# A change to a kernel

A Trainium2 kernel in raw Bass. Each change is traced through the code before it is run; then its result is given, and at the end why.

## The inputs

From the reference program:

~~~python
D_MODEL = 1024
BATCH = 1
SEQ = 512
DEPTH = 2
GRID_W = 64
CTX_LEN = 256
N_MIXERS = 4
F32 = jnp.float32
RMS_EPS = 1e-6
L2_EPS = 1e-6
ROPE_BASE = 10000.0
NA_HEADS = 16
NA_HEAD_DIM = D_MODEL // NA_HEADS
NA_WIN_ROWS = 8
NA_WIN_COLS = 16
GDN_HEADS = 8
GDN_HEAD_DIM = D_MODEL // GDN_HEADS
GDN_WIDTH = GDN_HEADS * GDN_HEAD_DIM
GDN_CONV = 3
GDN_CHUNK = 64
DIFF_HEADS = 8
DIFF_HEAD_DIM = D_MODEL // (2 * DIFF_HEADS)
DIFF_Q_BLOCK = 128
HY_ORDER = 2
HY_CONV = 3
HY_EMB_DIM = 33
HY_FILTER_WIDTH = 64
HY_MAX_DECAY = math.log(1e-2) / 0.3
HY_MIN_DECAY = math.log(1e-2) / 1.5
FFN_DIM = 2816
MOE_EXPERTS = 8
MOE_TOP_K = 2
MOE_FFN_DIM = 1408
kernel_name = 'hybrid_latent_diffusion_block'
~~~

The reference program's inputs, by name, type and shape:

~~~text
x: float32 [1, 512, 1024]
c: float32 [1, 1024]
ctx: float32 [1, 256, 1024]
c_ctx: float32 [1024]
ada_w: float32 [2, 1024, 6144]
ada_b: float32 [2, 6144]
norm_g: float32 [2, 2, 1024]
na_w_qkv: float32 [1024, 3072]
na_q_norm: float32 [64]
na_k_norm: float32 [64]
na_rpb: float32 [16, 15, 31]
na_w_o: float32 [1024, 1024]
gdn_w_qkv: float32 [1024, 3072]
gdn_conv: float32 [3, 3072]
gdn_w_gate: float32 [1024, 1024]
gdn_w_beta: float32 [2, 1024, 8]
gdn_w_decay: float32 [2, 1024, 8]
gdn_a_log: float32 [2, 8]
gdn_dt_bias: float32 [2, 8]
gdn_out_norm: float32 [128]
gdn_w_o: float32 [1024, 1024]
diff_w_qkv: float32 [1024, 3072]
diff_q_norm: float32 [64]
diff_k_norm: float32 [64]
diff_lambda: float32 [4, 64]
diff_out_norm: float32 [128]
diff_w_o: float32 [1024, 1024]
hy_w_in: float32 [1024, 3072]
hy_conv: float32 [3, 3072]
hy_filt_w1: float32 [33, 64]
hy_filt_b1: float32 [64]
hy_filt_freq: float32 [2, 64]
hy_filt_w2: float32 [64, 64]
hy_filt_b2: float32 [64]
hy_filt_w3: float32 [64, 4096]
hy_filt_b3: float32 [4096]
hy_skip: float32 [2, 1024]
hy_w_o: float32 [1024, 1024]
ffn_w_in: float32 [1, 1024, 5632]
ffn_w_out: float32 [1, 2816, 1024]
moe_router: float32 [1, 1024, 8]
moe_w_in: float32 [1, 8, 1024, 2816]
moe_w_out: float32 [1, 8, 1408, 1024]
~~~

## The kernel

This version passes the check below. Parts that the changes do not touch are left out, as marked.

~~~python
from contextlib import ExitStack
import numpy as np
import concourse.bass as bass
from concourse import mybir
F32 = mybir.dt.float32
U32 = mybir.dt.uint32
ALU = mybir.AluOpType
ACT = mybir.ActivationFunctionType
AX = mybir.AxisListType
P = 128
D = 1024
KD = D // P
CTX, LAT = 256, 512
TOK = CTX + LAT
GRID_R, GRID_C = 8, 64
BANK = 512
# ... lines 17 to 29 left out
WIN_SHIFT = (16, 8, 0)
# ... lines 31 to 36 left out
C_IDENT = 0
C_EPS = C_IDENT + P
# ... lines 39 to 58 left out
def constants():
# ... lines 60 to 63 left out
    c[:, C_IDENT:C_IDENT + P] = row == col
# ... lines 65 to 130 left out
def open_memory(nc, ctx, dram):
# ... lines 132 to 135 left out
    def sb(name, cols):
        return ctx.enter_context(nc.sbuf_tensor(name, [P, cols], F32))
# ... lines 138 to 141 left out
    m.const = sb("constants", C_ALL)
# ... lines 143 to 149 left out
    m.psum = [ctx.enter_context(nc.psum_tensor(f"bank{i}", [P, BANK], F32)) for i in range(8)]
    m.X = m.xt[:, :].rearrange("p (k t) -> p k t", k=KD)
    m.H = m.ht[:, :].rearrange("p (k t) -> p k t", k=KD)
# ... lines 153 to 157 left out
def const(m, at, cols=P):
    return m.const[:, at:at + cols]
def semaphores(m, phase, names):
    return [m.ctx.enter_context(m.nc.semaphore(f"{phase}_{n}")) for n in names.split()]
# ... lines 162 to 164 left out
BEGUN = 3
def modulation_scale(m, l, norm):
    g = m.small[:, S_NORM + (2 * l + norm) * KD:S_NORM + (2 * l + norm + 1) * KD]
    return m.nc.vector.scalar_tensor_tensor(out=m.MODA[:, l, norm], in0=m.MOD[:, l, 1 + 3 * norm], scalar=1.0,
                                            in1=g.unsqueeze(2).broadcast_to([P, KD, 2]), op0=ALU.add, op1=ALU.mult)
def load_and_norm(m, ahead):
# ... lines 171 to 175 left out
    m.norm_sems = semaphores(m, "norm", "summed root inverted spread scaled hidden")
    _, root, inverted, spread, scaled, hidden = m.norm_sems
    parts = [(CTX, TOK, 0), (0, CTX, 1)]
    m.norm_base = [0, 1, 1, 2, 2 * KD, 2 * KD]
    raw = cut(m, 0, 6 * D).rearrange("p (t d) -> p t d", t=6)
# ... lines 181 to 185 left out
    ident = const(m, C_IDENT)
    B = m.psum
# ... lines 188 to 190 left out
    with nc.Block() as block:
        @block.sync
        def _(sp):
            sp.dma_start(m.small[:, :], dram["small"]).then_inc(small_in, 16)
            sp.dma_start(m.const[:, 0:C_EARLY], dram["const"][:, 0:C_EARLY]).then_inc(small_in, 16)
            for t in range(6):
                src = dram["ctx"][0, t * P:(t + 1) * P, :] if t < 2 else lat[16 * (t - 2):16 * (t - 1)]
                sp.dma_start(raw[:, t, :], src).then_inc(tile_in[t], 16)
# ... lines 199 to 201 left out
            ahead(sp)
# ... lines 203 to 210 left out
        def _(pe):
            pe.wait_ge(small_in, 32)
            for n in range(12):
# ... lines 214 to 217 left out
                for k in range(4):
                    mm = nc.tensor.transpose(B[n % 4][:, k * P:(k + 1) * P],
                                             raw[:, n // 2, (4 * (n % 2) + k) * P:(4 * (n % 2) + k + 1) * P], ident)
                mm.then_inc(turned, 1)
            pe.wait_ge(inverted, 1)
            for bank, (t0, t1, _) in zip((B_LAT, B_CTX), parts):
                for t in range(t0 // P, t1 // P):
                    mm = nc.tensor.matmul(B[bank][:, t * P - t0:(t + 1) * P - t0], ss[:, t:t + 1].to_broadcast([P, P]), ident, start=True, stop=True)
# ... lines 226 to 242 left out
        def _(act):
            act.wait_ge(small_in, 32)
            nc.scalar.activation(sig, m.small[:, S_C:S_C + 2 * KD], ACT.Sigmoid).then_inc(silu_c, 1)
            for t in range(6):
                act.wait_ge(tile_in[t], 16)
                nc.scalar.activation(junk, raw[:, t, :], ACT.Square, accum_out=ss[:, t:t + 1]).then_inc(squared, 1)
                act.wait_ge(turned, 2 * t + 2)
                nc.scalar.copy(m.X[:, 4:8, t * P:(t + 1) * P], B[(2 * t + 1) % 4][:, :].rearrange("p (k t) -> p k t", k=4)).then_inc(odd_out, 1)
# ... lines 251 to 258 left out
            act.wait_ge(scaled, 2 * KD)
            for t0, t1, v in reversed(parts):
                for k in range(0, KD, 2):
                    nc.scalar.activation(m.H[:, k, t0:t1], m.H[:, k, t0:t1], ACT.Identity, bias=m.MOD[:, 0, 0, k, v:v + 1],
                                         scale=m.MODA[:, 0, 0, k, v:v + 1]).then_inc(hidden, 1)
        @block.vector
        def _(dve):
            dve.wait_ge(silu_c, 1)
            nc.vector.tensor_tensor(m.sc, sig, m.small[:, S_C:S_C + 2 * KD], ALU.mult).then_inc(silu_c, 1)
            for t in range(6):
                dve.wait_ge(turned, 2 * t + 1)
                nc.vector.tensor_copy(m.X[:, 0:4, t * P:(t + 1) * P], B[(2 * t) % 4][:, :].rearrange("p (k t) -> p k t", k=4)).then_inc(even_out, 1)
# ... lines 271 to 274 left out
            for k in range(KD):
                for b, (t0, t1, _) in enumerate(parts):
                    dve.wait_ge(spread, b + 1)
                    nc.vector.tensor_tensor(m.H[:, k, t0:t1], m.X[:, k, t0:t1], B[(B_LAT, B_CTX)[b]][:, 0:t1 - t0], ALU.mult).then_inc(scaled, 1)
# ... lines 279 to 285 left out
            dve.wait_ge(scaled, 2 * KD)
            for t0, t1, v in reversed(parts):
                for k in range(1, KD, 2):
                    nc.vector.tensor_scalar(m.H[:, k, t0:t1], m.H[:, k, t0:t1], m.MODA[:, 0, 0, k, v:v + 1], m.MOD[:, 0, 0, k, v:v + 1], ALU.mult,
                                            ALU.add).then_inc(hidden, 1)
def square_sums(m):
    if m.sq_sems is None:
        m.sq_sems = semaphores(m, "norm", "squared collected")
        m.sq_base = [0, 0]
    sems = m.sq_sems + m.sq_base
    m.sq_base = [m.sq_base[0] + KD, m.sq_base[1] + KD - 2]
    return sems
def collect_squares(m, pool, sems, e, first=0):
    squared, collected, squared_0, collected_0 = sems
    pool.wait_ge(squared, squared_0 + e + 1)
    if e > 1:
# ... lines 302 to 309 stand in the diff
        n = len(self.parts)
        m.norm_base = [b + u for b, u in zip(m.norm_base, (1, 2, 1, n, KD * n, KD * n))]
    def ready(self, k):
        return self.m.norm_sems[5], self.base[5] + (k + 1) * len(self.parts)
    def on_tensor(self, pe):
        m, nc = self.m, self.m.nc
        summed, _, inverted, spread, _, _ = m.norm_sems
        for t in range(TOK // P):
            for src in (m.sq_sum, m.sq):
                mm = nc.tensor.matmul(m.psum[0][:, t:t + 1], src[:, t * P:(t + 1) * P], const(m, C_MEAN, 1), start=(src is m.sq_sum),
                                      stop=(src is m.sq))
        mm.then_inc(summed, 1)
# ... lines 322 to 328 stand in the diff
        m, nc = self.m, self.m.nc
        summed, root, _, _, scaled, hidden = m.norm_sems
        tiles = slice(0, TOK // P)
        nc.scalar.activation(self.warm, const(m, C_EPS, 1), ACT.Sqrt).then_inc(root, 1)
        act.wait_ge(summed, self.base[0] + 1)
        nc.scalar.activation(self.rs[:, tiles], m.psum[0][:, tiles], ACT.Sqrt, bias=const(m, C_EPS, 1)).then_inc(root, 1)
        for k in range(KD):
            for b, (t0, t1, v) in enumerate(self.parts):
# ... lines 337 to 352 stand in the diff
    return cut(m, 19500 - 2 * BIAS_RUN, 2 * BIAS_RUN).rearrange("p (h n) -> p h n", h=2)
def load_attention_weights(m, sp, u, pair):
    wv = m.dram["na_w_qkv"].rearrange("(k p) (s n) -> p s k n", p=P, s=3)
    for s in range(3):
        sp.dma_start(attention_weights(m, u)[:, :, s * P:(s + 1) * P], wv[:, s, :, bass.ds(pair * P, P)]).then_inc(m.na_w_in[u], 16)
def load_attention_bias(m, sp, pair):
# ... lines 359 to 361 left out
def attention_ahead(m):
    m.na_w_in = semaphores(m, "na", "w_in0 w_in1")
    m.na_bias_in, = semaphores(m, "na", "bias_in")
    def ahead(sp):
# ... lines 366 to 368 left out
    return ahead
def neighbourhood_attention(m):
    nc, dram = m.nc, m.dram
    (projected, raw_out, v_out, squared, summed, root, inv, scaled, flipped, qk_ready, qk_gain, shifted, bias_ready, scored, biased, staged,
     maxed, exped, inverted, probs, turned, turned_out, weighted, out_copied, bias_used, ada_used, ada_out, ada_summed, mod_sum,
     ) = semaphores(
        m, "na", "projected raw_out v_out squared summed root inv scaled flipped qk_ready qk_gain shifted bias_ready scored biased staged "
# ... lines 376 to 397 left out
    S = area(4 * BANK).rearrange("p (s h n) -> p s h n", s=2, h=2)
# ... lines 399 to 401 left out
    ident = const(m, C_IDENT)
# ... lines 403 to 408 left out
    BATCHES = ((0, 4), (4, 6))
    NORM = {3: 0, 5: 1}
    ADA_SLABS = 2
# ... lines 412 to 416 left out
    def raw(t):
        c = (t // 4) * SLOT + 3 * KD * P + (t % 4) * 2 * P
        return m.ring[:, c:c + 2 * P]
# ... lines 420 to 429 left out
    with nc.Block() as block:
# ... lines 431 to 464 left out
        def _(pool):
            def square(t, pair):
# ... lines 467 to 469 left out
                nc.gpsimd.tensor_tensor(sq, raw(t), raw(t), ALU.mult).then_inc(squared, 1)
            def bias(n, u):
                h, var = divmod(n, 3)
                src = table[:, h, :].rearrange("p (c r) -> p c r", r=DR)
                last = 47 - WIN_SHIFT[var]
                src = src[:, last - 31:last + 1, 0:WIN_R][:, ::-1, ::-1]
# ... lines 476 to 497 left out
        def _(pe):
            pe.sem_inc(ada_used, 2 * ADA_SLABS)
            pe.sem_inc(weighted, N)
            def half_tile(n, pair, u):
# ... lines 502 to 504 left out
                for k in range(4 * (n % 2), 4 * (n % 2) + 4):
                    mm = nc.tensor.matmul(m.psum[6][:, 0:3 * P], m.H[:, k, t * P:(t + 1) * P], weights(u)[:, k, :],
# ... lines 507 to 509 left out
            def flip(g, pair):
                pe.wait_ge(scaled, pair * 2 + (g // 2 + 1))
                if g or not isinstance(pair, int) or pair:
                    pe.wait_ge(qk_ready, pair * 3 + g)
                for s in range(2):
                    for t in range(2):
                        mm = nc.tensor.transpose(m.psum[7][:, (2 * s + t) * P:(2 * s + t + 1) * P],
                                                 raw(2 * g + t)[:, s * P:(s + 1) * P], ident)
                mm.then_inc(flipped, 1)
            def scores(n, pair, u):
# ... lines 520 to 522 left out
                for h in range(2):
                    at_h = slice(64 * h, 64 * h + 64)
                    ctx_k = k_[at_h, u, 0:CTX]
                    if j < 4:
                        qs = q[at_h, u, CTX + j * P:CTX + (j + 1) * P]
                        keys = bass.AP(tensor=ctx_k.tensor, offset=ctx_k.offset, ap=[ctx_k.ap[0], [CTX + WIN_START[j], 2], [1, WIN]])
                        out = m.psum[h][:, :].rearrange("p (s n) -> p s n", s=2)
                    else:
                        qs, keys, out = q[at_h, u, (j - 4) * P:(j - 3) * P], ctx_k, m.psum[h][:, 0:CTX]
                    nc.tensor.matmul(out, qs, keys, start=True, stop=True).then_inc(scored, 1)
            def ada_products(i, u):
                for sl in range(ADA_SLABS):
                    s, per, upto, _ = ada_steps[u * ADA_SLABS + sl]
                    pe.wait_ge(ada_in[s], i * (16 * per) + 16 * upto)
                    for kk in range(2):
                        for j in range(4):
                            mm = nc.tensor.matmul(m.psum[7][32 * j:32 * j + 32, sl * WIN:(sl + 1) * WIN], m.sc32[:, 2 * j + kk, :],
                                                  ada_slab(s)[:, 2 * j + kk, :], start=(kk == 0), stop=(kk == 1), skip_group_check=True)
                    mm.then_inc(ada_used, 1)
            def begin_output(u0, u1):
                for x in range(u0, u1):
# ... lines 544 to 550 left out
                    mm = nc.tensor.matmul(m.psum[BEGUN_BANKS[g]][:, :], output_weights(m, g)[:, k, :], m.O[:, k, CTX:TOK], start=(k == 0),
# ... lines 552 to 555 left out
            for t in range(6):
                for n in (2 * t, 2 * t + 1):
                    if n:
                        half_tile(n, 0, 0)
                    else:
                        for k in range(4):
                            nc.tensor.matmul(m.psum[6][:, 0:3 * P], m.H[:, k, 0:P], weights(0)[:, k, :], start=(k == 0), stop=False)
# ... lines 563 to 566 left out
            def body(i, u, pair, more):
# ... lines 568 to 573 left out
                for n in range(N):
# ... lines 575 to 590 left out
                    for h in range(2):
                        pe.wait_ge(probs, (pair * N + n) * 2 + h + 1)
                        pe.wait_ge(turned_out, (pair * N + n) * 2 + h + 1)
                        for c in range(cols(n) // P):
                            mm = nc.tensor.transpose(m.psum[2 + h][:, c * P:(c + 1) * P], S[:, n % 2, h, c * P:(c + 1) * P], ident)
# ... lines 596 to 600 left out
                    if n == ADA_SUM_STEP:
                        pe.wait_ge(ada_out, pair + 1)
                        for g in range(2 * ADA_SLABS):
                            mm = nc.tensor.matmul(m.psum[5][:, CTX + 2 * g:CTX + 2 * g + 2], ada_rows[:, g * P:(g + 1) * P], const(m, C_FOUR, 2),
# ... lines 605 to 616 left out
                    if lat:
                        near, first = [(v[:, u], 2), (vs, 0), (vs, 1), (v[:, u], 4)][j]
                        vals += [(near, first), (near, first + 1)]
                    for c, (of, t) in enumerate(vals):
                        for h in range(2):
                            hd = slice(64 * h, 64 * h + 64)
                            out = m.psum[4][hd, j * P:(j + 1) * P] if lat else m.psum[5][hd, (j - 4) * P:(j - 3) * P]
# ... lines 624 to 628 left out
        def _(act):
            act.sem_inc(turned_out, 2)
            e64 = const(m, C_EPS + 1, 1)
            def take_raw(t, pair, u):
                act.wait_ge(projected, pair * 6 + (t + 1))
                nc.scalar.copy(raw(t), m.psum[6][:, 0:2 * P]).then_inc(raw_out, 1)
                nc.scalar.copy(v[:, u, t, :], m.psum[6][:, 2 * P:3 * P]).then_inc(v_out, 1)
            def take_root(batch, pair):
                t0, t1 = BATCHES[batch]
                act.wait_ge(summed, pair * 6 + t1)
                nc.scalar.activation(rstd[:, t0:t1], ss[:, t0:t1], ACT.Sqrt, bias=e64).then_inc(root, 1)
            def take_flipped(g, pair, u):
                act.wait_ge(flipped, pair * 3 + (g + 1))
                nc.scalar.activation(q[:, u, 2 * g * P:2 * (g + 1) * P], m.psum[7][:, 0:2 * P], ACT.Identity, scale=gain)
                nc.scalar.copy(k_[:, u, 2 * g * P:2 * (g + 1) * P], m.psum[7][:, 2 * P:4 * P]).then_inc(qk_ready, 1)
# ... lines 644 to 657 left out
            def body(i, u, pair, more):
                for n in range(N):
# ... lines 660 to 671 left out
                    for h in range(2):
                        act.wait_ge(turned, (pair * N + n) * 2 + h + 1)
                        act.wait_ge(weighted, pair * N + n + N)
                        nc.scalar.copy(PT[:, h, 0:cols(n)], m.psum[2 + h][:, 0:cols(n)]).then_inc(turned_out, 1)
                    if n == ADA_STEP:
                        act.wait_ge(ada_used, i * (2 * ADA_SLABS) + (2 * ADA_SLABS + (u + 1) * ADA_SLABS))
                        nc.scalar.copy(ada_rows, m.psum[7][:, :]).then_inc(ada_out, 1)
# ... lines 679 to 685 left out
        def _(dve):
# ... lines 687 to 690 left out
            def sums(t, pair):
                dve.wait_ge(squared, pair * 6 + (t + 1))
                nc.vector.tensor_reduce(ss[:, t], sq.rearrange("p (g n) -> p g n", g=4), AX.X, ALU.add).then_inc(summed, 1)
            def scale(batch, pair):
                t0, t1 = BATCHES[batch]
                dve.wait_ge(root, pair * 2 + (batch + 1))
                nc.vector.reciprocal(rstd[:, t0:t1], rstd[:, t0:t1]).then_inc(inv, 1)
# ... lines 698 to 701 left out
                op.then_inc(scaled, 1)
            def stage(n, pair, u):
# ... lines 704 to 708 left out
                for h in range(2):
# ... lines 710 to 713 left out
                    nc.vector.tensor_copy(S[:, n % 2, h, 0:CTX], m.psum[h][:, 0:CTX]).then_inc(staged, 1)
                for h in range(2):
# ... lines 716 to 719 left out
                    nc.vector.tensor_reduce(stats[:, b:b + 1], S[:, n % 2, h, 0:cols(n)], AX.X, ALU.max, negate=True).then_inc(maxed, 1)
# ... lines 721 to 734 left out
            def add_begun(g):
                dve.wait_ge(product, g + 1)
                nc.vector.scalar_tensor_tensor(out=m.X[:, g, CTX:TOK], in0=m.psum[BEGUN_BANKS[g]][:, :], scalar=m.MOD[:, 0, 2, g, 0:1],
                                               in1=m.X[:, g, CTX:TOK], op0=ALU.mult, op1=ALU.add).then_inc(added, 1)
            def body(i, u, pair, more):
                for n in range(N):
# ... lines 741 to 758 left out
                    if n == 3:
                        dve.wait_ge(weighted, pair * N + FIRST_LAT + N)
                        dve.wait_ge(ada_summed, pair + 1)
                        nc.vector.tensor_copy(m.O[:, bass.ds(pair, 1), 0:CTX], m.psum[5][:, 0:CTX].unsqueeze(1))
                        groups, first = 2 * ADA_SLABS, 2 * KD
                        b = m.small[:, bass.ds(pair * groups + (S_ADAB + first), groups)].unsqueeze(2).broadcast_to([P, groups, 2])
                        nc.vector.tensor_tensor(
                            m.mod[:, bass.ds(pair * (2 * groups) + 2 * first, 2 * groups)].rearrange("p (g v) -> p g v", v=2),
                            m.psum[5][:, CTX:CTX + 2 * groups].rearrange("p (g v) -> p g v", v=2), b, ALU.add).then_inc(mod_sum, 1)
# ... lines 768 to 772 left out
                nc.vector.tensor_copy(m.O[:, bass.ds(pair, 1), CTX:TOK], m.psum[4][:, :].unsqueeze(1)).then_inc(out_copied, 1)
# ... lines 774 to 781 left out
        before = n_slabs + same[at - 1] + 1 if at else same[-1] + 1
# ... lines 783 to 793 left out
def project_to_residual(m):
# ... lines 795 to 805 left out
    with nc.Block() as block:
        @block.scalar
        def _(act):
            for e, g in enumerate(ORDER):
# ... lines 810 to 812 left out
                nc.scalar.activation((m.sq if e else m.sq_sum)[:, :], m.X[:, g, :], ACT.Square).then_inc(squared, 1)
                if e == 3:
                    act.wait_ge(ada_product, 1)
                    nc.scalar.copy(ada_rows, m.psum[0][:, :]).then_inc(ada_copied, 1)
# ... lines 817 to 824 left out
        def _(pe):
            pe.wait_ge(w_in[0], 16 * BEGUN)
            for e, g in enumerate(ORDER):
# ... lines 828 to 834 left out
                for b, (t0, t1, _) in enumerate(parts):
                    first = KD - 1 if b == 0 and g < BEGUN else 0
                    for k in range(first, KD):
                        mm = nc.tensor.matmul(m.psum[2 * (g % 4) + b][:, 0:t1 - t0], output_weights(m, g)[:, k, :], m.O[:, k, t0:t1],
                                              start=(k == first), stop=(k == KD - 1))
                    mm.then_inc(product, 1)
                if e == 3:
                    pe.wait_ge(m.early_in, 16)
                    pe.wait_ge(added, added_0 + 2)
                    for kk in range(2):
                        for q in range(4):
                            mm = nc.tensor.matmul(m.psum[0][32 * q:32 * q + 32, :], m.sc32[:, 2 * q + kk, :], ada_slab[:, 2 * q + kk, :],
                                                  start=(kk == 0), stop=(kk == 1), skip_group_check=True)
                    mm.then_inc(ada_product, 1)
                if e == 4:
                    pe.wait_ge(ada_copied, 1)
                    for n in range(4):
                        mm = nc.tensor.matmul(m.psum[1][:, 2 * n:2 * n + 2], ada_rows[:, n * P:(n + 1) * P], const(m, C_FOUR, 2), start=True, stop=True)
                    mm.then_inc(ada_product, 1)
        @block.vector
        def _(dve):
            for e, g in enumerate(ORDER):
                for b, (t0, t1, v) in enumerate(parts):
                    dve.wait_ge(product, product_0 + e * 2 + b + 1)
                    nc.vector.scalar_tensor_tensor(out=m.X[:, g, t0:t1], in0=m.psum[2 * (g % 4) + b][:, 0:t1 - t0],
                                                   scalar=m.MOD[:, 0, 2, g, v:v + 1], in1=m.X[:, g, t0:t1],
                                                   op0=ALU.mult, op1=ALU.add).then_inc(added, 1)
                if e == 4:
                    dve.wait_ge(ada_product, 2)
                    b = m.small[:, S_ADAB + 48:S_ADAB + 52].unsqueeze(2).broadcast_to([P, ADA_EARLY, 2])
                    nc.vector.tensor_tensor(m.mod[:, 96:96 + 2 * ADA_EARLY].rearrange("p (g v) -> p g v", v=2),
                                            m.psum[1][:, 0:2 * ADA_EARLY].rearrange("p (g v) -> p g v", v=2), b, ALU.add).then_inc(mod_sum, 1)
# ... lines 867 to 872 left out
def swiglu_ahead(m):
    m.ffn_w_in = semaphores(m, "ffn", "w_in0 w_in1")
    def ahead(sp):
        for c in range(2):
            load_swiglu_chunk(m, sp, c, slice(c * P, (c + 1) * P))
    return ahead
def swiglu(m, pre, ahead):
    nc, dram = m.nc, m.dram
    FK = FFN // P
    CHUNKS = 2
    HT = TOK // 2
    HK, HF = KD // 2, FK // 2
    w_in = m.ffn_w_in
    out_in = semaphores(m, "ffn", "out_in0 out_in1 out_in2 out_in3")
    product, gated, silu_ok, added, acc_ok, mod_sum, copied, weights_ok, tokens_ok, late_ok, summed, ada_product = semaphores(
        m, "ffn", "product gated silu_ok added acc_ok mod_sum copied weights_ok tokens_ok late_ok summed ada_product")
# ... lines 889 to 893 left out
    p1, p5, u2 = (cut(m, (FK + 1) * TOK + n * HT, HT) for n in range(3))
    ada_rows = cut(m, (FK + 1) * TOK + 3 * HT, P)
    up = m.ring[:, 2 * SLOT:4 * SLOT]
    T1, T2, T4 = (up[:, n * HK * HT:(n + 1) * HK * HT].rearrange("p (k t) -> p k t", k=HK) for n in range(3))
    T3 = m.H[:, 0:HK, HT:TOK]
    ada_slab = up[:, 3 * HK * HT:3 * HK * HT + ADA * KD * P].rearrange("p (k n) -> p k n", k=KD)
    acc = up[:, 3 * HK * HT + ADA * KD * P:3 * HK * HT + 3 * ADA * KD * P // 2].rearrange("p (v n) -> p v n", v=2)[:, :, 0:ADA * P]
    adaw = dram["ada_w"][1].rearrange("(k p) n -> p k n", p=P)
    wo = dram["ffn_w_out"][0].rearrange("(k p) n -> p k n", p=P)
    B = m.psum
    UP = ("P1", "P5", "P6", "P2", "P7", "P3", "P4")
    CREDIT = 2 * len(UP)
    def raw(c, ab, half):
        return swiglu_chunk(m, c)[:, ab, half * HK:(half + 1) * HK, :]
    def combined(c, n):
        return slot(m, c)[:, 2 * KD * P + n * HK * P:2 * KD * P + (n + 1) * HK * P].rearrange("p (k n) -> p k n", k=HK)
# ... lines 910 to 915 left out
    O_T = HF * HT
    OT1 = m.ht[:, 0:O_T].rearrange("p (k t) -> p k t", k=HF)
    OT2, OT4 = (m.ring[:, SLOTS * SLOT - n * O_T:SLOTS * SLOT - (n - 1) * O_T].rearrange("p (k t) -> p k t", k=HF) for n in (2, 1))
    OT3 = G[:, 0:HF, HT:TOK]
# ... lines 920 to 930 left out
        before = sum(HELD[x][y] == n for x in range(r) for y in range(4))
        return buffer_in[n], (0 if n < 4 else 16 * FK) + 16 * (before + 1)
    with nc.Block() as block:
        @block.sync
        def _(sp):
            def body(i, c, first):
                if not first:
# ... lines 938 to 941 left out
            ahead(sp)
# ... lines 943 to 951 left out
            last = FK // CHUNKS - 1
            sp.wait_ge(product, done(last, 0, "P4"))
# ... lines 954 to 971 left out
        def _(pool):
            def body(i, c):
                a11, a12, a21, a22 = (raw(c, ab, half) for ab in range(2) for half in range(2))
# ... lines 975 to 978 left out
                pool.wait_ge(weights_ok, i * 8 + 4 * c + 1)
                nc.gpsimd.tensor_tensor(s2, s1, a11, ALU.subtract).then_inc(weights_ok, 1)
                nc.gpsimd.tensor_tensor(s3, a11, a21, ALU.subtract).then_inc(weights_ok, 1)
                pool.wait_ge(weights_ok, i * 8 + 4 * c + 2)
                nc.gpsimd.tensor_tensor(s4, a12, s2, ALU.subtract).then_inc(weights_ok, 1)
            body(0, 0)
# ... lines 985 to 990 stand in the diff
                    body(i, c)
            for r in range(PAIRS):
                a, b, c, d, e = (buffers[n] for n in HELD[r])
                at = 4 * FK + 4 * r
                for q in (2, 3, 0):
                    pool.wait_ge(*loaded(r, q))
# ... lines 997 to 1002 left out
                nc.gpsimd.tensor_tensor(c, a, c, ALU.subtract).then_inc(weights_ok, 1)
                pool.wait_ge(weights_ok, at + 2)
                pool.wait_ge(product, out_done(r, "P1"))
                nc.gpsimd.tensor_tensor(a, e, a, ALU.subtract).then_inc(weights_ok, 1)
# ... lines 1007 to 1009 left out
                nc.gpsimd.tensor_tensor(b, b, a, ALU.subtract).then_inc(weights_ok, 1)
# ... lines 1011 to 1014 left out
        def _(pe):
            pe.sem_inc(product, CREDIT)
            pe.sem_inc(gated, 4)
            pe.sem_inc(summed, 6)
            pe.sem_inc(copied, 4)
            pe.sem_inc(mod_sum, 1)
            pe.sem_inc(ada_product, 2)
            pre.on_tensor(pe)
            ones32 = const(m, C_ONES, 32)
# ... lines 1024 to 1039 stand in the diff
                    pe.wait_ge(weights_ok, i * 8 + 4 * c + 2)
                    pe.wait_ge(tokens_ok, 2)
                    pe.wait_ge(copied, i * 8 + 4 * c + 4 + 1)
                    multiply(x, s2, T2, first=False, last=False)
                    multiply(z, raw(c, 0, 1), m.H[:, HK:KD, 0:HT])
                    pe.wait_ge(weights_ok, i * 8 + 4 * c + 3)
                    pe.wait_ge(late_ok, 1)
                    pe.wait_ge(copied, i * 8 + 4 * c + 4 + 3)
                    multiply(x, s3, T3, first=False, last=False)
                    pe.wait_ge(weights_ok, i * 8 + 4 * c + 4)
                    multiply(y, s4, m.H[:, HK:KD, HT:TOK], first=False)
# ... lines 1051 to 1056 left out
                    pe.wait_ge(tokens_ok, 3)
                    pe.wait_ge(summed, i * 6 + 3 * c + 6 + 2)
                    multiply(x, raw(c, 1, 1), T4, first=False)
                    pe.wait_ge(copied, i * 8 + 4 * c + 4 + 4)
                    pe.wait_ge(mod_sum, i * 2 + c + 1)
                    nc.tensor.matmul(B[7][:, 0:2 * ADA], ada_rows, const(m, C_IDENT)[:, 0:P:32], start=True, stop=True).then_inc(ada_product, 1)
            for r in range(PAIRS):
# ... lines 1064 to 1066 left out
                def multiply(bank, w, t, first=True, last=True):
                    for k in range(HF):
                        mm = nc.tensor.matmul(bank[:, 0:HT], w[:, k, :], t[:, k, :], start=(first and k == 0), stop=(last and k == HF - 1),
                                              skip_group_check=True)
                    mm.then_inc(product, 1)
# ... lines 1072 to 1078 left out
                multiply(x, a, G[:, 0:HF, 0:HT], last=False)
                pe.wait_ge(*loaded(r, 1))
                pe.wait_ge(gated, 2 * FK + 4)
                multiply(z, b, G[:, HF:FK, 0:HT])
                pe.wait_ge(tokens_ok, 4)
                pe.wait_ge(weights_ok, 4 * FK + 4 * r + 1)
                multiply(y, e, OT1, last=False)
                pe.wait_ge(tokens_ok, 5)
                pe.wait_ge(weights_ok, 4 * FK + 4 * r + 3)
                pe.wait_ge(added, read("P1"))
                multiply(x, a, OT2, first=False, last=False)
                pe.wait_ge(weights_ok, 4 * FK + 4 * r + 4)
                pe.wait_ge(added, read("P5"))
                multiply(y, b, G[:, HF:FK, HT:TOK], first=False)
                pe.wait_ge(tokens_ok, 6)
                pe.wait_ge(weights_ok, 4 * FK + 4 * r + 2)
                pe.wait_ge(added, read("P6"))
                multiply(x, c, OT3, first=False)
                pe.wait_ge(tokens_ok, 7)
                pe.wait_ge(added, read("P2"))
                multiply(z, d, OT4)
        @block.scalar
        def _(act):
            pre.on_scalar(act)
            with act.Fori(0, FK // CHUNKS) as i:
                for c in range(CHUNKS):
# ... lines 1105 to 1107 left out
                    nc.scalar.copy(p1, x[:, 0:HT]).then_inc(copied, 1)
                    act.wait_ge(product, done(i, c, "P5"))
                    act.wait_ge(gated, i * 4 + 2 * c + 4)
                    nc.scalar.copy(p5, y[:, 0:HT]).then_inc(copied, 1)
                    act.wait_ge(product, done(i, c, "P6"))
                    act.wait_ge(summed, i * 6 + 3 * c + 3 + 3)
                    nc.scalar.copy(u2, x[:, 0:HT]).then_inc(copied, 1)
# ... lines 1115 to 1121 left out
            for e in range(KD):
# ... lines 1123 to 1130 left out
                nc.scalar.copy(order.rearrange("p (r c) -> p r c", c=GRID_C), m.X[:, g, CTX:TOK].rearrange("p (c r) -> p r c", r=GRID_R))\
                    .then_inc(copied, 1)
                act.wait_ge(copied, at + 1)
                nc.scalar.copy(m.X[:, g, CTX:TOK], order).then_inc(copied, 1)
                act.wait_ge(copied, at + 2)
                to = m.sq if e else m.sq_sum
                nc.scalar.activation(to[:, CTX:TOK], order, ACT.Square)
                nc.scalar.activation(to[:, 0:CTX], m.X[:, g, 0:CTX], ACT.Square).then_inc(squared, 1)
        @block.vector
# ... lines 1140 to 1153 stand in the diff
                    dve.wait_ge(ada_product, i * 4 + 2 * c + 1)
                    dve.wait_ge(ada_in, i * (16 * CHUNKS) + 16 * (c + 1))
                    for k in range(KD):
                        if k:
                            dve.wait_ge(acc_ok, i * (CHUNKS * 2 * KD) + ((c + 1) * KD + k) * 2)
                        for vec in range(2):
# ... lines 1160 to 1168 left out
                    nc.vector.tensor_tensor(sa[:, 0], p1, z[:, 0:HT], ALU.add).then_inc(summed, 1)
                    dve.wait_ge(product, done(i, c, "P7"))
                    dve.wait_ge(copied, i * 8 + 4 * c + 4 + 2)
                    nc.vector.tensor_tensor(p5, p5, x[:, 0:HT], ALU.add).then_inc(summed, 1)
                    dve.wait_ge(product, done(i, c, "P3"))
                    dve.wait_ge(copied, i * 8 + 4 * c + 4 + 3)
                    nc.vector.tensor_tensor(sa[:, 1], u2, y[:, 0:HT], ALU.add).then_inc(summed, 1)
# ... lines 1176 to 1178 left out
                    nc.vector.tensor_tensor(G[:, bass.ds(at, 1), lo], sa[:, 0:1], x[:, 0:HT].unsqueeze(1), ALU.mult).then_inc(gated, 1)
# ... lines 1180 to 1187 left out
                    nc.vector.tensor_tensor(G[:, bass.ds(at, 1), hi], sa[:, 1:2], p5.unsqueeze(1), ALU.mult).then_inc(gated, 1)
            def add(r, name):
                n = OUT.index(name)
                x, y, z = (B[3 * (r % 2) + b] for b in range(3))
                bank = {"P1": x, "P2": z, "P5": y, "P6": x, "P3": y, "P7": x, "P4": z}[name]
# ... lines 1193 to 1195 left out
                for row, half in {"P1": ((0, 0),), "P2": ((0, 0),), "P5": ((1, 1),), "P6": ((0, 1),), "P3": ((0, 1),),
                                  "P7": ((1, 1), (1, 0)), "P4": ((1, 0),)}[name]:
                    g = r + PAIRS * row
                    for t0, t1, v in (((0, CTX, 1), (CTX, HT, 0)) if half == 0 else ((HT, TOK, 0),)):
                        op = nc.vector.scalar_tensor_tensor(out=m.X[:, g, t0:t1], in0=bank[:, t0 - half * HT:t1 - half * HT],
                                                            scalar=m.MOD[:, 0, 5, g, v:v + 1], in1=m.X[:, g, t0:t1], op0=ALU.mult, op1=ALU.add)
# ... lines 1202 to 1204 left out
            nc.vector.tensor_tensor(OT1, G[:, 0:HF, hi], G[:, 0:HF, lo], ALU.subtract).then_inc(tokens_ok, 1)
            dve.wait_ge(tokens_ok, 4)
            nc.vector.tensor_tensor(OT2, G[:, HF:FK, hi], OT1, ALU.subtract).then_inc(tokens_ok, 1)
# ... lines 1208 to 1210 left out
            nc.vector.tensor_tensor(OT3, G[:, HF:FK, hi], OT3, ALU.subtract).then_inc(tokens_ok, 1)
            add(0, "P5")
            dve.wait_ge(tokens_ok, 5)
            nc.vector.tensor_tensor(OT4, G[:, HF:FK, lo], OT2, ALU.subtract).then_inc(tokens_ok, 1)
            for r in range(PAIRS):
                for name in OUT[3 if r == 0 else 0:]:
                    add(r, name)
                if r == 0:
                    dve.wait_ge(mod_sum, FK + 1)
                    for norm in range(2):
                        modulation_scale(m, 1, norm)
def experts(m):
# ... lines 1223 to 1254 left out
    HT = m.ht[:, 0:4 * D].rearrange("p (t d) -> p t d", t=4)
# ... lines 1256 to 1287 left out
    ident = const(m, C_IDENT)
    B = m.psum
# ... lines 1290 to 1307 left out
    with nc.Block() as block:
# ... lines 1309 to 1394 left out
        def _(pe):
# ... lines 1396 to 1401 left out
            for n, bank in enumerate(X_BANKS):
                half, t = divmod(n, 4)
                pe.wait_ge(added, added_0 + 4 * half + 4)
                for k in range(4):
                    mm = nc.tensor.transpose(B[bank][:, k * P:(k + 1) * P], m.X[:, 4 * half + k, CTX + t * P:CTX + (t + 1) * P], ident)
# ... lines 1407 to 1409 left out
            for kk in range(2):
                for q in range(4):
                    mm = nc.tensor.matmul(B[6][32 * q:32 * q + 32, :], router[:, 2 * q + kk, :], m.X[:, 2 * q + kk, CTX:TOK], start=(kk == 0),
# ... lines 1413 to 1466 left out
            def wide(it):
# ... lines 1468 to 1486 left out
                def ready(k):
                    if k >= 7:
                        pe.wait_ge(gated, it * EK + k + 1)
                second(it, nb, ready)
                pe.sem_inc(turned, SLABS)
            def narrow(it):
# ... lines 1493 to 1518 left out
                def ready(k):
                    if k == 4:
                        turn_back(SLABS - 1)
                    if k % 2 == 0:
                        pe.wait_ge(taken, it * SLABS + k // 2 + 1)
# ... lines 1524 to 1526 left out
        def _(act):
# ... lines 1528 to 1535 left out
            for t in (1, 3):
                nc.scalar.activation(HT[:, t, :], RT[:, t, :], ACT.Identity, scale=ss[:, t:t + 1]).then_inc(rows_scaled, 1)
# ... lines 1538 to 1540 left out
            for t in range(4):
                nc.scalar.dma_start(hidden[t * P:(t + 1) * P, :], HT[:, t, :]).then_inc(h_stored, 16)
# ... lines 1543 to 1573 left out
        def _(dve):
# ... lines 1575 to 1579 left out
            for n, bank in enumerate(X_BANKS):
                half, t = divmod(n, 4)
                dve.wait_ge(x_rows, n + 1)
                nc.vector.tensor_copy(RT[:, t, half * BANK:(half + 1) * BANK], B[bank][:, :]).then_inc(rows_out, 1)
            dve.wait_ge(shift_ok, 1)
            nc.vector.tensor_reduce(shift, shift_parts.rearrange("p k e -> p e k"), AX.X, ALU.add).then_inc(shift_ok, 1)
# ... lines 1586 to 1589 left out
            for t in (0, 2):
                nc.vector.tensor_scalar(HT[:, t, :], RT[:, t, :], ss[:, t:t + 1], None, ALU.mult).then_inc(rows_scaled, 1)
# ... lines 1592 to 1602 left out
            nc.vector.tensor_tensor(small[:, 0, :], top8[:, :, 1], top8[:, :, 0], ALU.subtract).then_inc(weights, 1)
# ... lines 1604 to 1634 left out
            nc.vector.tensor_tensor(late, ranks, count[:, 0:EXPERTS].unsqueeze(1).broadcast_to([P, 4, EXPERTS]), ALU.subtract).then_inc(rank_ok, 1)
            dve.wait_ge(rank_ok, 8)
            nc.vector.tensor_tensor(late, late, tok, ALU.subtract).then_inc(rank_ok, 1)
# ... lines 1638 to 1642 left out
            nc.vector.tensor_tensor(of(2, 0), place, late, ALU.subtract).then_inc(rank_ok, 1)
# ... lines 1644 to 1672 left out
            nc.vector.tensor_reduce(count[:, EXPERTS:EXPERTS + 1], count[:, 0:EXPERTS], AX.X, ALU.max).then_inc(table_ok, 1)
# ... lines 1674 to 1733 left out
class Steps:
    def __init__(self, sem, names):
        self.sem, self.names, self.next = sem, names, 0
# ... lines 1737 to 1749 left out
TILES = 6
# ... lines 1751 to 1764 left out
def delta_net(m, pre, ahead):
# ... lines 1766 to 1790 left out
    S, DM = tiles(PROBLEMS, CH), tiles(PROBLEMS, CH)
# ... lines 1792 to 1882 left out
    with nc.Block() as block:
# ... lines 1884 to 1912 left out
        def _(pe):
# ... lines 1914 to 1916 left out
            for k in range(KD):
                pe.wait_ge(*pre.ready(k))
# ... lines 1919 to 1941 left out
            def body(h, prep, scan):
                first = not scan
# ... lines 1944 to 2358 left out
        def _(dve):
            dve.sem_inc(dve_step, VE.credit)
            dve.sem_inc(dve_scan_step, VS.credit)
            pre.on_vector(dve)
# ... lines 2363 to 2386 left out
            nc.vector.tensor_tensor(coef[:, EKD], B[5][:, 0:GH * PROBLEMS].rearrange("p (h n) -> p h n", h=GH), coef[:, GC],
                                    ALU.subtract).then_inc(pre_dve, 1)
# ... lines 2389 to 2391 left out
            def body(h, prep, scan):
                def vn(s):
                    if not scan:
                        return
                    for d in range(2):
# ... lines 2397 to 2399 left out
                        nc.vector.tensor_tensor(cu[c, n, :], cu[c, n, :], B[SCAN + d][c, 0:P], ALU.subtract)\
# ... lines 2401 to 2419 left out
                def value_rows(r):
                    n0 = 3 * r
                    t0 = n0 % TILES
                    dve.wait_ge(act_step, SC.after(h, "Vc"))
                    nc.vector.tensor_tensor(vb[:, n0:n0 + 3, :], V[:, t0:t0 + 3, :], spread(hc[:, BETA, n0:n0 + 3], 3, P), ALU.mult)\
# ... lines 2425 to 2446 left out
                def add_group(g):
                    dve.wait_ge(product, product_0 + g + 1)
                    nc.vector.scalar_tensor_tensor(out=m.X[:, g, CTX:TOK], in0=B[g % 3][:, :], scalar=m.MOD[:, 1, 2, g, 0:1], in1=m.X[:, g, CTX:TOK],
# ... lines 2450 to 2511 left out
                for d in range(2):
                    dve.wait_ge(pool_step, GP.after(h, f"am0.{d}"))
                    nc.vector.tensor_tensor(T[:, of(d), :], same(ident64, TILES), AM[:, of(d), :], ALU.subtract)\
# ... lines 2515 to 2520 left out
                def level(l):
                    for d in range(2):
                        dve.wait_ge(pe_step, TE.after(h, f"u{l}.{d}"))
                        nc.vector.tensor_tensor(U[:, of(d), :], U[:, of(d), :], blocks(2 * d, TILES), ALU.subtract)\
                            .then_inc(dve_step, VE.step(f"U{l}.{d}"))
                        if l < LEVELS - 1:
                            dve.wait_ge(pe_step, TE.after(h, f"t{l}.{d}"))
                            nc.vector.tensor_tensor(T[:, of(d), :], T[:, of(d), :], blocks(2 * d + 1, TILES), ALU.subtract)\
# ... lines 2529 to 2554 left out
    for engine in (TE, SC, VE, GP, TS, SS, VS):
        assert engine.next == 0, engine.names[engine.next]
def build(nc, dram, out):
    with ExitStack() as ctx:
        m = open_memory(nc, ctx, dram)
        m.out = out
# ... lines 2561 to 2567 stand in the diff
        "moe_w_in", "moe_w_out"]
def kernel(**inputs):
    import concourse.bacc as bacc
    from concourse.bass_utils import run_bass_kernel_spmd
    nc = bacc.Bacc("TRN2", target_bir_lowering=False, num_devices=1)
    arrays = {n: np.ascontiguousarray(inputs[n]) for n in _INS}
    arrays["small"] = small_inputs(inputs)
# ... lines 2575 to 2583 left out
~~~

## The check

Each version is built for the chip and then run in the instruction-level simulator with its race detector on. The run must end, and the outputs must be finite and agree with the reference within bounds. A version can fail by a data race, a semaphore race, a deadlock, NaN or inf, wrong values, a read of memory that it has not written, or a refusal by the build. The simulator fills memory that was never written with NaN and refuses most reads of bytes that still belong to an earlier tile.

## Change 1, to the kernel above

~~~diff
--- before.py
+++ after.py
@@ -302,8 +302,8 @@
         pool.wait_ge(collected, collected_0 + e - 1)
     m.nc.gpsimd.tensor_tensor(m.sq_sum[:, first:TOK], m.sq_sum[:, first:TOK], m.sq[:, first:TOK], ALU.add).then_inc(collected, 1)
 class Norm:
-    def __init__(self, m, layer, norm):
-        self.m, self.layer, self.norm = m, layer, norm
+    def __init__(self, m, layer, norm, banks=(1, 2)):
+        self.m, self.layer, self.norm, self.banks = m, layer, norm, banks
         self.base = m.norm_base
         self.parts = [(CTX, TOK, 0), (0, CTX, 1)]
         self.rs, self.warm = cut(m, 0, TOK // P), cut(m, TOK // P, 1)
@@ -322,7 +322,7 @@
         pe.wait_ge(inverted, self.base[2] + 1)
         for b, (t0, t1, _) in enumerate(self.parts):
             for t in range(t0 // P, t1 // P):
-                mm = nc.tensor.matmul(m.psum[1 + b][:, t * P - t0:(t + 1) * P - t0], self.rs[:, t:t + 1].to_broadcast([P, P]), const(m, C_IDENT),
+                mm = nc.tensor.matmul(m.psum[self.banks[b]][:, t * P - t0:(t + 1) * P - t0], self.rs[:, t:t + 1].to_broadcast([P, P]), const(m, C_IDENT),
                                       start=True, stop=True)
             mm.then_inc(spread, 1)
     def on_scalar(self, act):
@@ -337,16 +337,18 @@
                 act.wait_ge(scaled, self.base[4] + k * len(self.parts) + b + 1)
                 nc.scalar.activation(m.H[:, k, t0:t1], m.H[:, k, t0:t1], ACT.Identity, bias=m.MOD[:, self.layer, 3 * self.norm, k, v:v + 1],
                                      scale=m.MODA[:, self.layer, self.norm, k, v:v + 1]).then_inc(hidden, 1)
-    def on_vector(self, dve):
+    def on_vector(self, dve, between=(KD, None)):
         m, nc = self.m, self.m.nc
         _, root, inverted, spread, scaled, _ = m.norm_sems
         tiles = slice(0, TOK // P)
         dve.wait_ge(root, self.base[1] + 2)
         nc.vector.reciprocal(self.rs[:, tiles], self.rs[:, tiles]).then_inc(inverted, 1)
         for k in range(KD):
+            if k == between[0]:
+                between[1]()
             for b, (t0, t1, _) in enumerate(self.parts):
                 dve.wait_ge(spread, self.base[3] + b + 1)
-                nc.vector.tensor_tensor(m.H[:, k, t0:t1], m.X[:, k, t0:t1], m.psum[1 + b][:, 0:t1 - t0], ALU.mult).then_inc(scaled, 1)
+                nc.vector.tensor_tensor(m.H[:, k, t0:t1], m.X[:, k, t0:t1], m.psum[self.banks[b]][:, 0:t1 - t0], ALU.mult).then_inc(scaled, 1)
 def attention_weights(m, u):
     return slot(m, u)[:, 0:3 * KD * P].rearrange("p (k n) -> p k n", k=KD)
 def attention_bias(m):
@@ -985,6 +987,8 @@
             pool.wait_ge(tokens_ok, 1)
             pool.wait_ge(*pre.ready(KD - 1))
             nc.gpsimd.tensor_tensor(T3, m.H[:, HK:KD, HT:TOK], T3, ALU.subtract).then_inc(late_ok, 1)
+            pool.wait_ge(tokens_ok, 2)
+            nc.gpsimd.tensor_tensor(T4, m.H[:, HK:KD, 0:HT], T2, ALU.subtract).then_inc(tokens_ok, 1)
             body(0, 1)
             with pool.Fori(1, FK // CHUNKS) as i:
                 for c in range(CHUNKS):
@@ -1024,16 +1028,17 @@
             with pe.Fori(0, FK // CHUNKS) as i:
                 for c in range(CHUNKS):
                     x, y, z = B[3 * c], B[3 * c + 1], B[3 * c + 2]
-                    def multiply(bank, w, t, first=True, last=True):
+                    def multiply(bank, w, t, first=True, last=True, as_ready=False):
                         for k in range(HK):
+                            if as_ready:
+                                pe.wait_ge(*pre.ready(k))
                             mm = nc.tensor.matmul(bank[:, 0:HT], w[:, k, :], t[:, k, :], start=(first and k == 0), stop=(last and k == HK - 1),
                                                   skip_group_check=True)
                         mm.then_inc(product, 1)
                     s1, s2, s3, s4 = (combined(c, n) for n in range(4))
                     pe.wait_ge(w_in[c], i * 32 + 32)
                     pe.wait_ge(gated, i * 4 + 2 * c + 2)
-                    pe.wait_ge(*pre.ready(HK - 1))
-                    multiply(x, raw(c, 0, 0), m.H[:, 0:HK, 0:HT], last=False)
+                    multiply(x, raw(c, 0, 0), m.H[:, 0:HK, 0:HT], last=False, as_ready=True)
                     pe.wait_ge(weights_ok, i * 8 + 4 * c + 1)
                     pe.wait_ge(tokens_ok, 1)
                     multiply(y, s1, T1, last=False)
@@ -1140,14 +1145,13 @@
         def _(dve):
             dve.sem_inc(acc_ok, 2 * KD)
             lo, hi = slice(0, HT), slice(HT, TOK)
-            pre.on_vector(dve)
-            dve.wait_ge(*pre.ready(HK - 1))
-            nc.vector.tensor_tensor(T1, m.H[:, 0:HK, hi], m.H[:, 0:HK, lo], ALU.subtract).then_inc(tokens_ok, 1)
+            def first_sum():
+                dve.wait_ge(*pre.ready(HK - 1))
+                nc.vector.tensor_tensor(T1, m.H[:, 0:HK, hi], m.H[:, 0:HK, lo], ALU.subtract).then_inc(tokens_ok, 1)
+            pre.on_vector(dve, between=(KD - 2, first_sum))
             dve.wait_ge(tokens_ok, 1)
             dve.wait_ge(*pre.ready(KD - 1))
             nc.vector.tensor_tensor(T2, m.H[:, HK:KD, hi], T1, ALU.subtract).then_inc(tokens_ok, 1)
-            dve.wait_ge(tokens_ok, 2)
-            nc.vector.tensor_tensor(T4, m.H[:, HK:KD, lo], T2, ALU.subtract).then_inc(tokens_ok, 1)
             with dve.Fori(0, FK // CHUNKS) as i:
                 for c in range(CHUNKS):
                     x, y, z = B[3 * c], B[3 * c + 1], B[3 * c + 2]
@@ -2561,7 +2565,7 @@
         load_and_norm(m, ahead=attention_ahead(m))
         neighbourhood_attention(m)
         project_to_residual(m)
-        swiglu(m, Norm(m, 0, 1), ahead=swiglu_ahead(m))
+        swiglu(m, Norm(m, 0, 1, banks=(6, 7)), ahead=swiglu_ahead(m))
         delta_net(m, Norm(m, 1, 0), ahead=delta_net_ahead(m))
         experts(m)
 _INS = ["x", "ctx", "ada_w", "na_w_qkv", "na_w_o", "gdn_w_qkv", "gdn_w_gate", "gdn_w_o", "ffn_w_in", "ffn_w_out",
~~~

### Trace

1. The hunks in order.
 - `Norm.__init__` gains `banks=(1, 2)`.
 - `on_tensor` writes the spread into `m.psum[self.banks[b]]`; `on_vector` reads from the same banks.
 - `on_vector` gains `between=(KD, None)`, a call made before trip `k == between[0]`.
 - The pool stream gains a wait `tokens_ok >= 2` and the T4 subtraction, between T3 and `body(0, 1)`.
 - The tensor stream replaces one `ready(HK - 1)` wait with a `ready(k)` wait per k in the first product.
 - The vector stream moves T1 into `first_sum`, called at k = 6, and drops T4 with its wait.
 - `build` passes `banks=(6, 7)` to the swiglu norm. `delta_net`'s norm keeps the defaults.

2. Defaults. With `between=(KD, None)`, k runs 0..7 and never equals 8, so `None` is never called. `delta_net`'s `pre.on_vector(dve)` therefore behaves as before on banks 1 and 2. `banks[b]` has two entries and `parts` has two. The latent part takes 512 columns of bank 6 and the context part 256 columns of bank 7, each within a 2 KiB bank.

3. Can earlier readers of banks 6 and 7 still be active when the spread writes them? `project_to_residual` uses `m.psum[2 * (g % 4) + b]`, so g % 4 = 3 touches 6 and 7. Its vector reads increment `added`, which `Norm.on_tensor` does not wait on. But `on_tensor` opens with matmuls reading `m.sq_sum` and `m.sq` into bank 0 with no wait at all, and those buffers are written by scalar and pool in the earlier phase. The phases are separate `nc.Block()`s, so the ordering has to come from the block's end, which covers banks 6 and 7 equally with 0, 1 and 2. The spread also follows `inverted`, in turn after `root`.

4. Who writes banks 6 and 7 next within swiglu? The loop's x, y, z are `B[3 * c]` to `B[3 * c + 2]`, banks 0..5. The printed write to `B[7]` is the `ada_rows` matmul near the end of trip c; any use of bank 6 would fall in left-out lines 1051 to 1056, after P3 (P1, P5, P6, P2, P7, P3 and P4 name the seven products). All of that follows `pe.wait_ge(tokens_ok, 2)` in program order. Count 2 comes from T2, issued after `dve.wait_ge(*pre.ready(KD - 1))`. `ready(7)` is base + 16 increments of `hidden`, each preceded by its `scaled` count, and `scaled` fires when the vector read of the bank completes. All sixteen reads of banks 6 and 7 are therefore finished before tensor writes either. No collision.

5. Was the bank move needed, and is it complete? P5 writes y = bank 1 after `tokens_ok >= 1`, which now arrives before vector trips k = 6 and 7 have read the spread. With banks (1, 2) that would collide; with (6, 7) bank 1 is idle then. P2 writes bank 2, also idle. P1 writes bank 0, holding the mean sums that scalar reads in `Sqrt`. The first P1 matmul waits `ready(0)`, whose `hidden` increments depend on `scaled`, then `spread`, then `inverted`, then `root`, which that Sqrt fires. The read has ended.

6. The wait per k in P1. `multiply(..., as_ready=True)` reads `H[:, k, 0:384]` after `hidden >= base + 2(k + 1)`: k = 0 needs base + 2, k = 3 needs base + 8. In this norm only scalar increments `hidden`, k by k and both parts per k, so count 2(k + 1) means both parts of slice k have landed. Columns 0..383 span context 0..255 and latent 256..383; both are covered. Later loop trips repeat constants already met. Product counts stay at one increment per `multiply`, and start/stop placement is unchanged.

7. Does `first_sum` deadlock the vector stream? At k = 6 vector has issued 12 `scaled` increments, and it waits for `hidden` base + 8. Scalar needs `scaled` only up to base + 8 for k = 0..3, all already issued. Scalar waits on nothing from trips 6 or 7 before that. Vector resumes, writes H[6] and H[7], and scalar finishes them. T1 reads H slices 0..3 and writes the up area, disjoint from H[6] and H[7]. Vector then waits `tokens_ok >= 1` before T2 reads T1, a read after a write on one engine.

8. T3 on pool overwrites `m.H[:, 0:HK, HT:TOK]`, which T1 reads. Its wait `tokens_ok >= 1` follows T1's completion, and it also waits `ready(KD - 1)`. P1 reads columns 0..383 only, whereas T3 writes 384..767. No overlap.

9. T4 on pool reads `H[:, 4:8, 0:384]` and T2. The H slices are covered by `pre.ready(KD - 1)` on the same queue, and T2 by `tokens_ok >= 2`, fired by T2's own instruction. All operands are SBUF with shape [128, 4, 384], legal on GpSimd and of the same form as T3. T1, T2 and T4 occupy elements 0, 1536 and 3072 of `up`, each 1536 long; `ada_slab` starts at 4608 and `acc` after it, so the vector accumulation that now starts earlier misses T2 and T4.

10. Can the tokens_ok counts mix, now that two engines increment it? T1 makes 1. T2 waits for 1, then makes 2. Pool waits for 2, then makes 3. Each step is ordered after the last. The next increment is vector's OT1, making 4. Before P4, tensor waits `tokens_ok >= 3`, and P4 accumulates into x. Vector's `G` product reads `x[:, 0:HT]`, though its wait stands in left-out lines 1176 to 1178. Printed lines give a second order: sync's output loads follow `done(last, 0, "P4")`, and the loop's `gated` results depend on finished x sums. Count 4 thus follows the completed loop, hence 3. `dve.wait_ge(tokens_ok, 4)` can be met only by OT1.

11. Correction to step 10: the sync wait orders the loads, not OT1 itself. The order of OT1 rests on vector consuming the final x sums, which P4 completes. Those data dependencies are unchanged by the diff. The same chain protects T2 and `H[4:8, lo]`, now read by pool, against later overwrites by output buffers, OT1 or OT2.

12. Does the new pool wait close a cycle? Pool runs `body(0, 0)`, T3, T4, then `body(0, 1)`. T2 needs T1 and scalar's last `hidden`, neither of which needs pool's later work. Tensor at c = 0 needs `weights_ok` up to 4 from `body(0, 0)`, `late_ok` 1 from T3 and `tokens_ok` 3 from T4, all issued before `body(0, 1)`. At c = 1 it needs weights 5 to 8, issued next. No cycle. Vector's accumulation at c = 0 needs `ada_product >= 1`, met by the credit of 2.

13. The removed `dve.wait_ge(tokens_ok, 2)` only protected T2 for the T4 that left with it. No later printed vector line in the loop reads T2 or T4. At the output, vector reads G and OT buffers under their own counts.

14. Weighing. No certain fault was found. The riskiest new accesses are vector's reads of the spread in banks 6 and 7 while tensor has already started its products, and T4's move to pool. The first closes on tensor's `pe.wait_ge(tokens_ok, 2)` behind `ready(KD - 1)`, the second on `pool.wait_ge(tokens_ok, 2)` and tensor's `tokens_ok >= 3`. The remaining doubt is in the left-out lines around the gating waits. The forecast is a pass.

Verdict before the run: it passes the check (chance of passing: 93 in 100).

### Result

The version passed the check. It also gave the right result on a Trainium2 chip.

## Why change 1 passed

A near version failed with a data race:

~~~text
PsumBankConflict: PSUM bank conflict (core 0): PE WRITE(bank1) and the earlier DVE READ(bank1) both use PSUM bank 1, partitions 0-31, and nothing orders them: the earlier instruction is DVE instruction #658 and engine PE is only synchronized with DVE instructions through #655.
Prior Instruction I-4508 : DVE TensorTensor wait:S[norm_spread]>=3 out=[dt.float32@hidden_set+5632:[[6144, 128], [1, 512]]] in=[dt.float32@residual_set+5632:[[6144, 128], [1, 512]], dt.float32@bank1_set:[[512, 128], [1, 512]]] op=AluOpType.mult  update:S[norm_scaled]++1
[cut]
~~~

From that version to this one:

~~~diff
--- before.py
+++ after.py
@@ -303,6 +303,6 @@
     m.nc.gpsimd.tensor_tensor(m.sq_sum[:, first:TOK], m.sq_sum[:, first:TOK], m.sq[:, first:TOK], ALU.add).then_inc(collected, 1)
 class Norm:
-    def __init__(self, m, layer, norm):
-        self.m, self.layer, self.norm = m, layer, norm
+    def __init__(self, m, layer, norm, banks=(1, 2)):
+        self.m, self.layer, self.norm, self.banks = m, layer, norm, banks
         self.base = m.norm_base
         self.parts = [(CTX, TOK, 0), (0, CTX, 1)]
@@ -323,5 +323,5 @@
         for b, (t0, t1, _) in enumerate(self.parts):
             for t in range(t0 // P, t1 // P):
-                mm = nc.tensor.matmul(m.psum[1 + b][:, t * P - t0:(t + 1) * P - t0], self.rs[:, t:t + 1].to_broadcast([P, P]), const(m, C_IDENT),
+                mm = nc.tensor.matmul(m.psum[self.banks[b]][:, t * P - t0:(t + 1) * P - t0], self.rs[:, t:t + 1].to_broadcast([P, P]), const(m, C_IDENT),
                                       start=True, stop=True)
             mm.then_inc(spread, 1)
@@ -349,5 +349,5 @@
             for b, (t0, t1, _) in enumerate(self.parts):
                 dve.wait_ge(spread, self.base[3] + b + 1)
-                nc.vector.tensor_tensor(m.H[:, k, t0:t1], m.X[:, k, t0:t1], m.psum[1 + b][:, 0:t1 - t0], ALU.mult).then_inc(scaled, 1)
+                nc.vector.tensor_tensor(m.H[:, k, t0:t1], m.X[:, k, t0:t1], m.psum[self.banks[b]][:, 0:t1 - t0], ALU.mult).then_inc(scaled, 1)
 def attention_weights(m, u):
     return slot(m, u)[:, 0:3 * KD * P].rearrange("p (k n) -> p k n", k=KD)
@@ -2566,5 +2566,5 @@
         neighbourhood_attention(m)
         project_to_residual(m)
-        swiglu(m, Norm(m, 0, 1), ahead=swiglu_ahead(m))
+        swiglu(m, Norm(m, 0, 1, banks=(6, 7)), ahead=swiglu_ahead(m))
         delta_net(m, Norm(m, 1, 0), ahead=delta_net_ahead(m))
         experts(m)
~~~

The easiest break was PSUM bank 1. `first_sum` now runs at k = 6, so `tokens_ok` reaches 1 while vector still has trips 6 and 7 of the spread to read. Tensor then passes `pe.wait_ge(tokens_ok, 1)` and `multiply(y, s1, T1, last=False)` writes y = `B[1]`.

In the near version the norm read `m.psum[1 + b]`, that is bank 1 for the latent part. Its message names this: PE WRITE(bank1) against a DVE TensorTensor reading `bank1_set` into `hidden_set+5632`. With 768 columns per slice, 5632 = 7 * 768 + 256, so it is k = 7, latent part. PE was synchronized with DVE only through #655, the read was #658. That the PE write is the P5 product is likely; the message as shown prints no PE instruction.

`Norm(m, 0, 1, banks=(6, 7))` moves the spread away from y. The printed later write of `B[7]` comes behind `pe.wait_ge(tokens_ok, 2)`, which T2 fires after `dve.wait_ge(*pre.ready(KD - 1))`, hence after all sixteen spread reads. The deciding rule is the message's: same bank and partitions on two engines need an order. The Trainium skill's PSUM page says the same for the chip.

The trace in hindsight. The forecast was right. Step 5 decided it, with step 4 for the later writes. Step 10 is right at "P4 accumulates into x": the loop's seven printed `multiply` calls stand in the order of `UP`, so P4 is `multiply(x, raw(c, 1, 1), T4, first=False)`, and step 11's "the final x sums, which P4 completes" holds too. The table in `add`, with `"P4": z`, is for the output products only. Step 10's use of sync's wait to place count 4 after the loop does not hold; step 11 corrects it, since that wait orders the loads and not OT1. Step 4's place for bank 6 and step 10's gating order rested on left-out lines, and step 3 rested on what the end of an `nc.Block()` orders, which is not printed. The pass settles those doubts for the simulator, and the chip run gave the right result.

To carry over. When a sum is moved ahead of the last reads of a PSUM operand so that matmuls start earlier, check whether those matmuls write the bank still being read, and that later writers of the new bank wait for its last read.
